# A change to a kernel

A Trainium2 kernel in raw Bass. Each change is traced through the code before it is run; then its result is given, and at the end why.

## The inputs

From the reference program:

~~~python
D_MODEL = 2048
BATCH = 1
SEQ = 256
DEPTH = 1
HEAD_DIM = 128
N_ATT_HEADS = 8
N_KV_GROUPS = 2
HEADS_PER_GROUP = N_ATT_HEADS // N_KV_GROUPS
ATT_WIDTH = N_ATT_HEADS * HEAD_DIM
KV_WIDTH = N_KV_GROUPS * HEAD_DIM
N_CONV_GROUPS = 8
CONV_WIDTH = N_CONV_GROUPS * HEAD_DIM
MIX_WIDTH = ATT_WIDTH + CONV_WIDTH
N_MIX_GROUPS = N_ATT_HEADS + N_CONV_GROUPS
N_BRANCH = 3
CMP_BLOCK = 32
CMP_STRIDE = 16
CMP_HIDDEN = 512
SLC_BLOCK = 64
N_SELECT = 16
WINDOW = 512
Q_BLOCK = 128
CONV_K = 3
PEER_HEADS = 8
N_KEYS = 128
N_EXPERTS = N_KEYS * N_KEYS
PEER_QDIM = 256
PEER_HALF = PEER_QDIM // 2
PEER_TOPK = 16
TOKEN_CHUNK = 128
ALPHA = (2.0 * DEPTH) ** 0.25
BETA = (8.0 * DEPTH) ** -0.25
LN_EPS = 1e-5
RMS_EPS = 1e-6
NEG_INF = -1e30
FORCE_BONUS = 1e4
SPLIT_SIZES = (ATT_WIDTH, KV_WIDTH, KV_WIDTH, KV_WIDTH, KV_WIDTH, KV_WIDTH, KV_WIDTH,
               N_ATT_HEADS * N_BRANCH, CONV_WIDTH, CONV_WIDTH, CONV_WIDTH)
IN_WIDTH = sum(SPLIT_SIZES)
def setup_inputs(seed: int = 0) -> dict:
    key = jax.random.key(seed)
    ks = jax.random.split(key, 24)
    L, D = DEPTH, D_MODEL
    nrm = lambda k, shape, sc: jax.random.normal(k, shape, jnp.float32) * sc
    col_scale = np.concatenate([
        np.ones(ATT_WIDTH), np.ones(KV_WIDTH), np.full(KV_WIDTH, BETA), np.ones(KV_WIDTH),
        np.full(KV_WIDTH, BETA), np.ones(KV_WIDTH), np.full(KV_WIDTH, BETA),
        np.ones(N_ATT_HEADS * N_BRANCH), np.full(CONV_WIDTH, BETA), np.ones(CONV_WIDTH),
        np.ones(CONV_WIDTH)]).astype(np.float32)
    return {
        'x': nrm(ks[0], (BATCH, SEQ, D), 1.0),
        'w_in': nrm(ks[1], (L, D, IN_WIDTH), D ** -0.5) * jnp.asarray(col_scale),
        'cmp_k_pos': nrm(ks[2], (L, CMP_BLOCK, HEAD_DIM), 0.1),
        'cmp_k_w1': nrm(ks[3], (L, CMP_BLOCK * HEAD_DIM, CMP_HIDDEN), (CMP_BLOCK * HEAD_DIM) ** -0.5),
        'cmp_k_b1': nrm(ks[4], (L, CMP_HIDDEN), 0.01),
        'cmp_k_w2': nrm(ks[5], (L, CMP_HIDDEN, HEAD_DIM), CMP_HIDDEN ** -0.5),
        'cmp_v_pos': nrm(ks[6], (L, CMP_BLOCK, HEAD_DIM), 0.1),
        'cmp_v_w1': nrm(ks[7], (L, CMP_BLOCK * HEAD_DIM, CMP_HIDDEN), (CMP_BLOCK * HEAD_DIM) ** -0.5),
        'cmp_v_b1': nrm(ks[8], (L, CMP_HIDDEN), 0.01),
        'cmp_v_w2': nrm(ks[9], (L, CMP_HIDDEN, HEAD_DIM), CMP_HIDDEN ** -0.5),
        'conv_w': nrm(ks[10], (L, CONV_K, CONV_WIDTH), 0.5),
        'head_norm_g': 1.0 + nrm(ks[11], (L, MIX_WIDTH), 0.02),
        'w_out': nrm(ks[12], (L, MIX_WIDTH, D), BETA * MIX_WIDTH ** -0.5),
        'ln1_g': 1.0 + nrm(ks[13], (L, D), 0.02),
        'ln1_b': nrm(ks[14], (L, D), 0.01),
        'w_query': nrm(ks[15], (L, D, PEER_HEADS * PEER_QDIM), D ** -0.5),
        'sub_keys': nrm(ks[16], (L, PEER_HEADS, 2, N_KEYS, PEER_HALF), PEER_HALF ** -0.5),
        'expert_u': nrm(ks[17], (L, N_EXPERTS, D), D ** -0.5),
        'expert_v': nrm(ks[18], (L, N_EXPERTS, D), BETA),
        'ln2_g': 1.0 + nrm(ks[19], (L, D), 0.02),
        'ln2_b': nrm(ks[20], (L, D), 0.01),
    }
def setup_inputs(seed=0):
    import zlib
    import numpy as np
    out = dict(_drawn_inputs(seed))
    spreads = {}
    factors = {'cmp_k_pos': 3.051, 'cmp_k_b1': 31.207, 'cmp_v_b1': 2.96, 'ln2_g': 8.508, 'ln2_b': 16.746}
    for name, (base, spread) in spreads.items():
        noise = np.random.default_rng([zlib.crc32(name.encode()), seed]).standard_normal(out[name].shape)
        drawn = base * np.exp(spread * noise) if base else spread * noise
        out[name] = __import__('jax').numpy.asarray(drawn.astype(out[name].dtype))
    for name, factor in factors.items():
        out[name] = (out[name] * factor).astype(out[name].dtype)
    return out
~~~

## The kernel

This version passes the check below. Parts that the changes do not touch are left out, as marked.

~~~python
import concourse.bass as bass
from concourse import mybir
F32 = mybir.dt.float32
F32R = mybir.dt.float32r
BF16 = mybir.dt.bfloat16
U32 = mybir.dt.uint32
ALU = mybir.AluOpType
ACT = mybir.ActivationFunctionType
AX = mybir.AxisListType
P = 128
D = 2048
SEQ = 256
KC = D // P
# ... lines 14 to 23 left out
NCMP = (SEQ - 32) // 16 + 1
CHID = 512
NKEY = 128
TOPK = 16
NU = 16
RU = 8
RV = 7
# ... lines 31 to 37 stand in the diff
LEAD = 3
G_TOK = 8
NG_T = P // G_TOK
PICKS = (P, P - TOPK)
# ... lines 42 to 48 stand in the diff
QBANK = (4, 2)
SBANK = (7, 6)
ALPHA = 2.0 ** 0.25
SCALE = HD ** -0.5
LN_EPS = 1e-5
RMS_EPS = 1e-6
# ... lines 55 to 90 left out
def build(nc, x, w_in, cmp_k_pos, cmp_k_w1, cmp_k_b1, cmp_k_w2, cmp_v_pos, cmp_v_w1, cmp_v_b1, cmp_v_w2,
          conv_w, head_norm_g, w_out, ln1_g, ln1_b, w_query, sub_keys, expert_u, expert_v, ln2_g, ln2_b, out):
    x_v = x[0].rearrange("(t p) d -> p t d", p=P)
    out_v = out[0].rearrange("(t p) d -> p t d", p=P)
# ... lines 95 to 101 left out
    def at(name, shape, dt, offset=None):
        n = 2 if dt is BF16 else 4
        for s in shape[1:]:
            n *= s
        if offset is None:
            offset, top[0] = top[0], top[0] + (n + 31) // 32 * 32
        assert offset + n <= nc.sbuf_usable_end, name
        return nc.alloc_sbuf_tensor_at(name, shape, dt, offset=offset)
    K = 1024
# ... lines 111 to 119 left out
    oc = o_ring + 16 * K
    top[0] = oc + 128 * K
    xh = at("xh", [P, 2, D], F32, oc + 16 * K)
    mix_hi = at("mix_hi", [P, KC, SEQ], F32R, oc + 32 * K)
    mix_lo = at("mix_lo", [P, KC, SEQ], F32R, oc + 48 * K)
    pos = [oc + 64 * K]
# ... lines 126 to 162 left out
    assert pos[0] <= oc + 96 * K, pos[0] - oc
    pos[0] = oc + 96 * K
# ... lines 165 to 167 left out
    sq = at("sq", [P, 8, SEQ], F32, oc + 108 * K)
    w1_ring = at("w1_ring", [P, 5, 2, CHID], F32, oc + 108 * K)
    blk = at("blk", [P, 32, 30], F32, o_qT)
    blk_hl = at("blk_hl", [P, 2, 32, 64], F32R, oc + 32 * K)
    hraw = at("hraw", [62, 2, CHID], F32, oc + 48 * K)
    hid = at("hid", [32, 2, CHID], F32, oc + 52 * K)
    hidT = at("hidT", [P, 2, 4, 32], F32, oc + 56 * K)
    w2 = at("w2", [P, 2, 4, HD], F32, oc + 58 * K)
    gw_hl = at("gw_hl", [P, KC, 64], F32R, oc + 48 * K)
    gw = at("gw", [P, KC, 24], F32, oc + 52 * K)
    g_raw = at("g_raw", [56, SEQ], F32, oc + 54 * K)
    hT = at("hT", [P, KC, HTW], F32, o_act)
    mixr = at("mixr", [P, KC, P], F32, o_act + 16 * K + 128)
    skeys = at("skeys", [P, 16, P], F32, oc + 64 * K)
    ln_g = at("ln_g", [P, D], F32, oc + 118 * K)
    ln_b = at("ln_b", [P, D], F32, oc + 56 * K)
    wo_ring = at("wo_ring", [P, 4, 4, 512], F32, o_ring)
    wq_ring = [at(f"wq_ring{i}", [P, 4, 4, 512], F32, (oc + 64 * K, oc + 32 * K)[i]) for i in range(2)]
    scores = at("scores", [P, 16, 2, NKEY], F32, oc + 112 * K)
    rpos = [oc + 104 * K]
    def rtmp(name, shape, dt=F32):
# ... lines 189 to 193 left out
        assert rpos[0] <= oc + 112 * K, name
        return t
    rs2 = rtmp("rs2", [P, 2, NKEY])
# ... lines 197 to 205 left out
    gb = rtmp("gb", [2, 2, 2 * NKEY])
    o_lo = top[0]
    w_lo = at("w_lo", [P, RING, 512], F32R)
    eid = at("eid", [P, NU, TOPK], U32, o_lo)
    b_val = at("b_val", [P, NU, TOPK], F32, o_lo + 1 * K)
    b_id = at("b_id", [P, 2, NU, TOPK], F32, o_lo + 2 * K)
    u_dot = at("u_dot", [P, NU, TOPK], F32, o_lo + 4 * K)
    gate = at("gate", [P, NU, TOPK], F32, o_lo + 5 * K)
    n_max = at("n_max", [P, NU], F32, o_lo + 6 * K)
    g_sum = at("g_sum", [P, NU], F32, o_lo + 6 * K + 64)
    g_inv = at("g_inv", [P, NU], F32, o_lo + 6 * K + 128)
    l2st = at("l2st", [P, 2, 4, 6], F32, o_lo + 6 * K + 192)
    l2mv = at("l2mv", [P, 2, 2], F32, o_lo + 6 * K + 384)
    l2rs = at("l2rs", [P, 2], F32, o_lo + 6 * K + 416)
# ... lines 220 to 223 left out
    pickT = at("pickT", [P, 2, 3, P], F32, o_lo + 6 * K + 512)
    hot1 = at("hot1", [P, 2, G_TOK, FD], F32, o_lo + 9 * K + 512)
    hot2 = at("hot2", [P, 2, G_TOK, NKEY], F32, o_act + 8 * K)
    dense0 = at("dense0", [P, FD, P], F32, oc + 96 * K)
    dense1 = [at("dense1a", [P, FA, P], F32, oc + 116 * K), at("dense1b", [P, FD - FA, P], F32, oc + 16 * K)]
    y0 = at("y0", [P, D], F32, oc + 96 * K)
    skT = at("skT", [P, 16, P], F32, oc + 96 * K)
    o_u = o_act + 16 * K + 128
    u_home = [o_u + 16 * K, o_u + 24 * K] + [o_ring + 8 * K * i for i in range(4)] + [o_u, o_u + 8 * K]
    v_home = [oc + 64 * K + 8 * K * i for i in range(4)] + [oc + 32 * K, oc + 40 * K, o_act]
# ... lines 234 to 241 stand in the diff
    iota_row = at("iota_row", [P, FD], F32)
    iota16 = iota_key[:, 0:16]
    eps = at("eps", [P, 2], F32)
    warm = at("warm", [P, 1], F32)
    lnst = at("lnst", [P, 2, 4, 6], F32)
    lnmv = at("lnmv", [P, 2, 2], F32)
# ... lines 248 to 251 left out
    psum_all = nc.alloc_psum_tensor("psum_all", [P, 8, 512], F32)
    bank = [psum_all[:, i, :] for i in range(8)]
    names = """s_ident s_const s_small s_cw2 s_skeys s_lnrow s_ln2row s_out
        tr_done tr_hi tr_lo params_T params_ok s_gw gw_hi_ok gw_ready gate_mm graw_ok gateT_mm gsum_ok gate_sig gates_ok
        blk_raw blk_hi_ok blk_ready hid_mm hraw_ok hsum_mm hid_ready hidT_mm hidT_ok cmp_mm cmp_ok
        hi_done lo_done slot_used acc_act acc_dve
        qk_done biased exps probs_ready pt_done pt_act pt_dve o_done y_att
        squared y_conv norm_mm rms_ok mixf_ready mix_hi_ok mix_ready
# ... lines 260 to 266 stand in the diff
    s_wh = [nc.alloc_semaphore(f"s_wh{i}") for i in range(4)]
    s_w1 = [nc.alloc_semaphore(f"s_w1_{i}") for i in range(5)]
    s_wa = [nc.alloc_semaphore(f"s_wa{i}") for i in range(4)]
# ... lines 270 to 276 stand in the diff
            n *= s
        names_ = "abc"[:len(shape)]
        if len(shape) == 1:
            return bank[i][:, 0:n]
        return bank[i][:, 0:n].rearrange("p (%s) -> p %s" % (" ".join(names_), " ".join(names_)),
                                         **dict(zip(names_, shape)))
# ... lines 283 to 291 left out
        before = [m for m in range(n) if JOBS[m][0] % 2 == JOBS[n][0] % 2]
# ... lines 293 to 303 left out
    def _(sp):
        def load_x(q):
            sp.dma_start(xh[:, :, 512 * q:512 * q + 512], x_v[:, :, 512 * q:512 * q + 512]).then_inc(s_x[q], 16)
        def load_tile(n):
            t, hh = divmod(n, 2)
            g, kind = (t - 2) // 10, kind_of(t)
            rows = slice(8 * hh, 8 * hh + 8)
            if n >= 4:
                sp.wait_ge(S["lo_done"], chunk_end(n - 4))
            if kind in "KV":
                for b in range(2):
                    sp.dma_start(w_ring[:, n % 4, :, 128 * b:128 * b + 128], kv_v["KV".index(kind), g, b][:, rows, :]
# ... lines 316 to 318 left out
            for m in range(2):
                sp.dma_start(w_ring[:, n % 4, 4 * m:4 * m + 4, :], win_v[:, 8 * hh + 4 * m:8 * hh + 4 * m + 4, col:col + 256]
                             ).then_inc(s_w[n % 4], 16)
        for n in range(2):
            for m in range(2):
                load_x(2 * n + m)
                sp.dma_start(w_ring[:, n, 4 * m:4 * m + 4, :], win_v[:, 8 * n + 4 * m:8 * n + 4 * m + 4, KV0:KV0 + 256]
# ... lines 326 to 328 left out
        def load_wq(j, q):
            for n in range(2):
                sp.dma_start(wq_ring[j % 2][:, q, 2 * n:2 * n + 2, :],
                             wq_v[:, 4 * q + 2 * n:4 * q + 2 * n + 2, 512 * j:512 * j + 512]
                             ).then_inc((s_wa, s_wb)[j % 2][q], 16)
        for j in range(4):
            for r in range(4):
                sp.wait_ge(S["lo_done"], chunk_end(2 * TILES + 4 * j + r - 4))
                k = KORD[j][4 * r]
                for m in range(2):
                    sp.dma_start(wo_ring[:, r, 2 * m:2 * m + 2, :],
                                 wout_v[:, k + 2 * m:k + 2 * m + 2, 512 * j:512 * j + 512]).then_inc(s_w[r], 16)
                if j == 2:
                    sp.wait_ge(S["sk_mm"], 4)
                    sp.wait_ge(S["y_conv"], 4)
                    sp.wait_ge(S["norm_mm"], 8)
                    load_wq(0, r)
        sp.wait_ge(S["slot_used"], N_ITEMS)
        sp.dma_start(ln_b[:, :], ln1_b.partition_broadcast(P).rearrange("p a d -> p (a d)")).then_inc(S["s_lnb"], 16)
        for q in range(3):
            load_wq(1, q)
        sp.wait_ge(S["h1_ok"], 1)
        load_wq(1, 3)
        for j in range(2, 4):
# ... lines 353 to 376 stand in the diff
        pool.drain()
        nc.gpsimd.affine_select(out=ident[:, :], in_=ident[:, :], compare_op=ALU.not_equal, fill=1.0,
                                base=0, pattern=[[-1, P]], channel_multiplier=1).then_inc(S["s_ident"], 1)
        small = [
            (prow[40:72, :], cmp_k_pos[0]),
# ... lines 382 to 389 left out
        for dst, src in small:
            pool.dma_start(dst, src).then_inc(S["s_small"], 16)
# ... lines 392 to 404 left out
        nc.gpsimd.iota(iota_key[:, :], [[1, NKEY]], base=0, channel_multiplier=0, **kw)
        nc.gpsimd.iota(iota_row[:, :], [[1, FD]], base=NKEY - FD, channel_multiplier=0, **kw)
# ... lines 407 to 410 left out
        nc.gpsimd.tensor_scalar(distc[:, :, :], distc[:, :, :], -15.5, None, ALU.add)
# ... lines 412 to 442 left out
        def gather_u(n, k):
# ... lines 444 to 450 left out
            if m >= RU:
                pool.wait_ge(S["dots_done"], m - RU + 1)
            nc.gpsimd.indirect_dma_start(out=u_slot[m % RU][:, :], out_offset=None, in_=expert_u[0],
                                         in_offset=bass.IndirectOffsetOnAxis(ap=eid[:, n, k:k + 1], axis=0)
                                         ).then_inc(s_u[m % RU], 16)
        def gather_v(n, k):
            m = TOPK * n + k
            if m == 0:
# ... lines 459 to 468 stand in the diff
                                             bounds_check=ROWS - 1, oob_is_err=False).then_inc(s_v[m % RV], 16)
            else:
                nc.gpsimd.indirect_dma_start(out=v_slot[m % RV][:, :], out_offset=None, in_=expert_v[0], in_offset=src
                                             ).then_inc(s_v[m % RV], 16)
        for m in range(TOPK * AHEAD):
            gather_u(m // TOPK, m % TOPK)
            if m == TOPK * AHEAD - 9:
                for k in range(EARLY_V):
# ... lines 477 to 486 stand in the diff
            gather_v(m // TOPK, m % TOPK)
    @block.tensor
    def _(pe):
        def t_slot(t, c):
            n = T(t, c)
            pe.wait_ge(S["lo_done"], n + 1)
            r = n % RING
            for kk in range(2):
                k = 2 * c + kk
                for b in range(2):
                    o = bank[t % 2][:, 256 * b:256 * b + 256]
                    half = slice(128 * b, 128 * b + 128)
                    if kind_of(t) != "V":
                        w = slice(256 * kk + 128 * b, 256 * kk + 128 * b + 128)
                        pairs = ((w_hi[:, r, w], act_hi[:, k, :]), (w_hi[:, r, w], act_lo[:, k, :]),
                                 (w_lo[:, r, w], act_hi[:, k, :]))
                    else:
                        w = slice(256 * kk, 256 * kk + 256)
# ... lines 505 to 510 left out
        def transpose_unit(u):
# ... lines 512 to 515 left out
            for kk in range(2):
                for t in range(2):
                    col = 128 * (2 * u + kk)
                    ins = nc.tensor.transpose(bank[4 + u % 4][:, 256 * kk + 128 * t:256 * kk + 128 * t + 128],
                                              xh[:, t, col:col + 128], ident[:, :])
# ... lines 521 to 535 left out
        def hid_sum(kv):
            pe.wait_ge(S["hraw_ok"], kv + 1)
            nc.tensor.matmul(bank[(2, 4)[kv]][0:30, :], ident[0:62, 32:62], hraw[0:62, kv, :], start=False, stop=True,
                             skip_group_check=True).then_inc(S["hsum_mm"], 1)
        def hid_transposes():
            pe.wait_ge(S["hid_ready"], 2)
            for kv in range(2):
                for m in range(4):
                    o = bank[5][:, 128 * kv + 32 * m:128 * kv + 32 * m + 30]
                    ins = nc.tensor.transpose(o, hid[0:30, kv, 128 * m:128 * m + 128], ident[0:30, 0:30])
# ... lines 546 to 564 left out
        def gate_transposes():
            pe.wait_ge(S["graw_ok"], 1)
            for t in range(2):
                ins = nc.tensor.transpose(bank[7][:, 64 * t:64 * t + 56], g_raw[0:56, 128 * t:128 * t + 128], ident[0:56, 0:56])
# ... lines 569 to 637 left out
        def query_mm(n, c, k):
            h, ts = JOBS[n]
            j = h // 2
            cols = slice(0 if 0 in ts else P + 2, SEQ + 2 if 1 in ts else P + 2)
# ... lines 642 to 682 left out
        nc.tensor.transpose(bank[2][:, 104:136], lnrow[0:32, :], ident[0:32, 0:32]).then_inc(S["params_T"], 1)
# ... lines 684 to 719 left out
        for j in range(4):
# ... lines 721 to 731 left out
            for i in range(KC):
# ... lines 733 to 738 left out
                if j == 1 and i < 4:
                    for a in range(4):
                        ins = nc.tensor.transpose(bank[2 + i][:, 128 * a:128 * a + 128], skeys[:, 4 * i + a, :], ident[:, :])
# ... lines 742 to 774 left out
        def transpose_stats(t, b):
            pe.wait_ge(S["std_ok"], t + 1)
            pe.wait_ge(S["mean_ok"], t + 1)
            nc.tensor.transpose(bank[b][0:2, 0:P], st2[:, t, :], ident[:, :]).then_inc(S["st_mm"], 1)
# ... lines 779 to 801 left out
                    query_mm(n, c, k)
                if c == 0 and n > 2:
                    scores_of(n - 1)
        scores_of(len(JOBS) - 1)
        def pick_transposes(t):
            pe.wait_ge(S["coef_ok"], (PH, NU - 1)[t])
# ... lines 808 to 814 stand in the diff
            pe.wait_ge(S["hot_ok"], g + 1)
# ... lines 816 to 857 stand in the diff
    def _(act):
        at_item = [0]
        def hi_to(end):
            while at_item[0] < end:
                n = at_item[0]
                key = ORDER[n]
# ... lines 864 to 874 left out
                nc.scalar.activation(w_hi[:, n % RING, :], raw_item(n), ACT.Copy).then_inc(S["hi_done"], 1)
                at_item[0] += 1
        def transpose_hi(u):
            act.wait_ge(S["tr_done"], u + 1)
            nc.scalar.activation(act_hi[:, 2 * u:2 * u + 2, :], bview(4 + u % 4, 2, SEQ), ACT.Copy
                                 ).then_inc(S["tr_hi"], 1)
        def tile_out(t, dst, src, scale=1.0):
            act.wait_ge(S["slot_used"], done(t))
            nc.scalar.activation(dst, src, ACT.Copy, scale=scale).then_inc(S["acc_act"], 1)
        def evict(t):
            g, kind = (t - 2) // 10, kind_of(t)
            if kind == "K":
                tile_out(t, kT[g][:, :, :], bview(t % 2, 2, SEQ))
            if kind == "V":
                tile_out(t, v_sb[g][:, :, :, :].rearrange("p t b c -> p (t b c)"), bank[t % 2][:, :])
            if kind == "Q":
# ... lines 891 to 893 left out
                tile_out(t, qT[:, 2 * p:2 * p + 2, :], bview(t % 2, 2, SEQ), SCALE)
            if kind == "C":
                tile_out(t, c_sb[:, :, :], bview(t % 2, 2, SEQ))
        def block_hi(kv):
            act.wait_ge(S["blk_raw"], kv + 1)
            nc.scalar.activation(blk_hl[:, kv, :, 0:30], blk[:, :, :], ACT.Copy).then_inc(S["blk_hi_ok"], 1)
        def hidden_raw(kv):
            act.wait_ge(S["hid_mm"], kv + 1)
            nc.scalar.activation(hraw[0:62, kv, :], bank[(2, 4)[kv]][0:62, :], ACT.Copy).then_inc(S["hraw_ok"], 1)
# ... lines 903 to 921 left out
        def probs_out(g, r):
            act.wait_ge(S["pt_done"], R * g + r + 1)
            nc.scalar.activation(pT1[:, :, :, :].rearrange("p b c t -> p (b c t)"), bank[4][:, :], ACT.Copy
                                 ).then_inc(S["pt_act"], 1)
        def att_out(g, r):
# ... lines 927 to 929 left out
            nc.scalar.activation(y_sb[:, r, :], bank[6][:, 0:SEQ], ACT.Copy).then_inc(S["y_att"], 1)
# ... lines 931 to 946 left out
        def mix_att(g):
            act.wait_ge(S["mixf_ready"], (1, 2)[g])
            nc.scalar.activation(mix_hi[:, R * g:R * g + R, :], y_sb[:, 0:4, :], ACT.Copy).then_inc(S["mix_hi_ok"], 1)
# ... lines 950 to 961 left out
        nc.scalar.activation(gw_hl[:, :, 0:24], gw[:, :, :], ACT.Copy).then_inc(S["gw_hi_ok"], 1)
        hi_to(20)
        block_hi(1)
        for t in range(2, TILES):
            for c in range(8):
# ... lines 967 to 969 left out
                if (t, c) == (3, 7):
                    act.wait_ge(S["gate_mm"], 1)
                    nc.scalar.activation(g_raw[0:56, :], bank[3][0:56, 0:SEQ], ACT.Copy).then_inc(S["graw_ok"], 1)
# ... lines 973 to 1050 left out
        for n in range(4):
            hi_to(O(1, 4 + n))
            act.wait_ge(S["sk_mm"], n + 1)
            nc.scalar.activation(skT[:, 4 * n:4 * n + 4, :].rearrange("p a n -> p (a n)"), bank[2 + n][:, :],
                                 ACT.Copy).then_inc(S["sk_ok"], 1)
        hi_to(N_ITEMS)
        nc.scalar.activation(ident_a[:, :], ident[:, :], ACT.Copy, scale=ALPHA)
        table_of(ACT.Sqrt)
        def row_out(t, k0, k1, b, ready):
            act.wait_ge(S["yt_mm"], ready)
            for k in range(k0, k1):
                ins = nc.scalar.activation(hT[:, k, TCOL[t]], bank[b][:, 128 * (k - k0):128 * (k - k0) + 128], ACT.Copy,
# ... lines 1063 to 1067 left out
        def stats_out(t, b):
            act.wait_ge(S["st_mm"], t + 1)
            nc.scalar.activation(stT[0:2, t, :], bank[b][0:2, 0:P], ACT.Copy).then_inc(S["stT_ok"], 1)
        def query_out(n):
            h, ts = JOBS[n]
            b = h % 2
            cols = slice(0 if 0 in ts else P + 2, SEQ + 2 if 1 in ts else P + 2)
            sem, count = query_done(n)
            act.wait_ge(S[sem], count)
            nc.scalar.activation(qp[:, b, :, cols], psum_all[:, QBANK[b]:QBANK[b] + 2, cols], ACT.Copy
                                 ).then_inc(S["qp_ok"], 1)
        def gb_out(n):
            b = JOBS[n][0] % 2
            act.wait_ge(S["gb_mm"], gb_count(n))
            nc.scalar.activation(gb[0:2, b, :].rearrange("p (c n) -> p c n", c=2),
                                 psum_all[0:2, QBANK[b]:QBANK[b] + 2, 384:512], ACT.Copy).then_inc(S["gb_ok"], 1)
        def score_out(n):
# ... lines 1085 to 1088 left out
            nc.scalar.activation(scores[:, 2 * h + ts[0]:2 * h + ts[-1] + 1, :, :],
                                 bview(SBANK[h % 2], 2, 2, NKEY)[:, ts[0]:ts[-1] + 1, :, :], ACT.Copy
# ... lines 1091 to 1097 left out
        def expo_gate(n):
            act.wait_ge(S["ids_ok"], n + 2)
            nc.scalar.activation(b_val[:, n, :], b_val[:, n, :], ACT.Exp, bias=n_max[:, n:n + 1],
                                 scale=lnrs[:, n // PH:n // PH + 1], accum_out=g_sum[:, n:n + 1]).then_inc(S["exp_ok"], 1)
        def gelu_unit(n):
            act.wait_ge(S["dots_done"], TOPK * (n + 1))
            nc.scalar.activation(u_dot[:, n, :], u_dot[:, n, :], ACT.Gelu_apprx_tanh).then_inc(S["gelu_ok"], 1)
        def diagonals(n):
            act.wait_ge(S["coef_ok"], n + 1)
            if n >= 2:
                act.wait_ge(S["v_used"], TOPK * (n - 1))
            for k in range(TOPK):
                ins = nc.scalar.activation(diag[:, n % 2, k, :], ident[:, :], ACT.Copy, scale=gate[:, n, k:k + 1])
            ins.then_inc(S["diag_ok"], 1)
        def root(t):
            act.wait_ge(S["var2_ok"], t + 1)
            nc.scalar.activation(l2rs[:, t:t + 1], l2mv[:, t, 1:2], ACT.Sqrt, bias=eps2[:, 0:1]
# ... lines 1115 to 1122 left out
        for n in range(2, len(JOBS)):
            query_out(n)
            if 0 in JOBS[n][1]:
                gb_out(n)
            score_out(n)
            if n in (5, 7, 8):
                expo_gate((5, 7, 8).index(n))
                gelu_unit((5, 7, 8).index(n))
# ... lines 1131 to 1143 stand in the diff
            else:
                nc.scalar.activation(dense1[0][:, :, cols].rearrange("p f t -> p t f"), src[:, :, 0:FA], ACT.Copy)
                nc.scalar.activation(dense1[1][:, :, cols].rearrange("p f t -> p t f"), src[:, :, FA:FD], ACT.Copy
                                     ).then_inc(S["dense_ok"], 1)
        def unit(n):
            expo_gate(n)
            gelu_unit(n)
        act.wait_ge(S["eps2_ok"], 1)
        unit(3)
        diagonals(0)
        diagonals(1)
        unit(4)
        diagonals(2)
        unit(5)
        diagonals(3)
        unit(6)
        unit(7)
        diagonals(4)
        unit(8)
        diagonals(5)
        unit(9)
        diagonals(6)
        unit(10)
        picks_out(0)
        unit(11)
        diagonals(7)
# ... lines 1170 to 1181 stand in the diff
    @block.vector
    def _(dve):
        V = nc.vector
        at_item = [0]
        def lo_to(end):
            while at_item[0] < end:
                n = at_item[0]
                dve.wait_ge(S["hi_done"], n + 1)
                V.tensor_tensor(w_lo[:, n % RING, :], raw_item(n), w_hi[:, n % RING, :].bitcast(F32), ALU.subtract
                                ).then_inc(S["lo_done"], 1)
                at_item[0] += 1
        def transpose_lo(u):
            dve.wait_ge(S["tr_hi"], u + 1)
            V.tensor_tensor(act_lo[:, 2 * u:2 * u + 2, :], bview(4 + u % 4, 2, SEQ),
                            act_hi[:, 2 * u:2 * u + 2, :].bitcast(F32), ALU.subtract).then_inc(S["tr_lo"], 1)
        def blocks(kv):
            dve.wait_ge(S["slot_used"], done(kv))
            for g in range(NG):
                for hh in range(2):
                    src = bank[kv][:, 256 * g + 16 * hh:256 * g + 16 * hh + 240].rearrange("p (n s) -> p s n", s=16)
                    add = params[:, 40 + 32 * kv + 16 * hh:56 + 32 * kv + 16 * hh].unsqueeze(2).to_broadcast([P, 16, NCMP])
                    V.tensor_tensor(blk[:, 16 * hh:16 * hh + 16, 15 * g:15 * g + 15], src, add, ALU.add)
            dve.drain().then_inc(S["blk_raw"], 1)
            dve.drain().then_inc(S["acc_dve"], 1)
        def blocks_lo(kv):
            dve.wait_ge(S["blk_hi_ok"], kv + 1)
            V.tensor_tensor(blk_hl[:, kv, :, 32:62], blk[:, :, :], blk_hl[:, kv, :, 0:30].bitcast(F32), ALU.subtract
                            ).then_inc(S["blk_ready"], 1)
            dve.drain()
        def bias(g, r):
            dve.wait_ge(S["qk_done"], R * g + r + 1)
            sl = nslope[:, R * g + r:R * g + r + 1]
            V.scalar_tensor_tensor(sc1[:, :, :], dist1[:, :].unsqueeze(1).to_broadcast([P, 2, 256]), sl,
                                   bview(2, 2, 256), ALU.mult, ALU.add)
            V.scalar_tensor_tensor(sc0[:, :, :], dist0[:, :].unsqueeze(1).to_broadcast([P, 2, 128]), sl,
                                   bview(3, 2, 128), ALU.mult, ALU.add)
            V.scalar_tensor_tensor(scc[:, :, 0:NCMP], distc[:, :, 0:NCMP], sl,
                                   bank[3][:, 256:288].rearrange("p (t n) -> p t n", t=2)[:, :, 0:NCMP],
                                   ALU.mult, ALU.add)
# ... lines 1221 to 1225 left out
            V.tensor_scalar(nmx[:, :], mx[:, :], -1.0, None, ALU.mult).then_inc(S["biased"], 1)
        def scale(g, r):
            dve.wait_ge(S["exps"], R * g + r + 1)
            V.reciprocal(rg[:, :], sums[:, :])
            V.tensor_tensor(scc[:, :, 0:NCMP], scc[:, :, 0:NCMP], validc[:, :, 0:NCMP], ALU.mult)
            dve.drain()
            V.tensor_tensor(rg[:, :], rg[:, :], gates[:, R * g + r, :], ALU.mult)
            dve.drain()
            V.tensor_tensor(sc1[:, :, :], sc1[:, :, :], rg[:, 0:2].unsqueeze(2).to_broadcast([P, 2, 256]), ALU.mult)
            V.tensor_tensor(sc0[:, :, :], sc0[:, :, :], rg[:, 2:4].unsqueeze(2).to_broadcast([P, 2, 128]), ALU.mult)
            V.tensor_tensor(scc[:, :, 0:NCMP], scc[:, :, 0:NCMP],
                            rg[:, 4:6].unsqueeze(2).to_broadcast([P, 2, NCMP]), ALU.mult
                            ).then_inc(S["probs_ready"], 1)
        def probs_out(g, r):
            dve.wait_ge(S["pt_done"], R * g + r + 1)
            V.tensor_copy(pT0[:, :, :], bview(5, 2, 128))
            V.tensor_copy(pTc[0:16, :, :], bank[5][0:16, 256:512].rearrange("p (t n) -> p t n", t=2)
                          ).then_inc(S["pt_dve"], 1)
        def conv_in(t):
            dve.wait_ge(S["slot_used"], done(t))
            dve.wait_ge(S["acc_act"], evicted(t - 1)[1])
            V.tensor_tensor(cu[:, :, 2:SEQ + 2], bview(t % 2, 2, SEQ), c_sb[:, :, :], ALU.mult
                            ).then_inc(S["acc_dve"], 1)
            dve.drain()
        def conv_tap(t, tap):
            g, pair = (t - 2) // 10, (t - 2) % 10 // 8
            for b in range(2):
                w = params[:, 8 * tap + R * g + 2 * pair + b:8 * tap + R * g + 2 * pair + b + 1]
                if tap == 0:
                    V.tensor_scalar(cv[:, b, :], cu[:, b, 0:SEQ], w, None, ALU.mult)
                else:
                    V.scalar_tensor_tensor(cv[:, b, :], cu[:, b, tap:tap + SEQ], w, cv[:, b, :], ALU.mult, ALU.add)
            dve.drain()
        def conv_out(t):
            pair = (t - 2) % 10 // 9
            dve.wait_ge(S["slot_used"], done(t))
            V.tensor_tensor(y_sb[:, 4 + 2 * pair:6 + 2 * pair, :], bview(t % 2, 2, SEQ), cv[:, :, :], ALU.mult)
# ... lines 1263 to 1279 left out
        def out_rows(j):
            acc = (6, 0)[j % 2]
            dve.wait_ge(S["slot_used"], O(j, KC - 1) + 1)
            for b in range(2):
                cols = xh[:, b, 512 * j:512 * j + 512]
# ... lines 1285 to 1308 left out
        for t in range(2, TILES):
            for c in range(8):
                lo_to(T(t, c))
                first = 2 if t < 10 else 5
# ... lines 1313 to 1410 left out
        def last_row(t):
            cols = xh[:, t, 1536:2048]
            V.scalar_tensor_tensor(cols, cols, ALPHA, bank[t][:, :], ALU.mult, ALU.add).then_inc(S["row3_ok"], 1)
            dve.drain()
            V.bn_stats(lnst[:, t, 3, :], cols)
        def mean_of(t):
# ... lines 1417 to 1419 left out
            V.tensor_scalar(st2[:, t, 0:1], lnmv[:, t, 0:1], -1.0, None, ALU.mult).then_inc(S["mean_ok"], 1)
# ... lines 1421 to 1439 left out
        def first_ids():
            dve.wait_ge(S["score_ok"], 1)
            src = scores[:, 0, :, :]
# ... lines 1443 to 1476 left out
        def ids(n):
# ... lines 1478 to 1480 left out
            src = scores[:, 2 * h + t, :, :]
            for a in range(2):
                V.max(t_val[:, a, 0:8], src[:, a, :])
            dve.drain()
            for a in range(2):
                V.max_index(t_idx[:, a, 0:8], t_val[:, a, 0:8], src[:, a, :])
                V.match_replace(rs2[:, a, :], t_val[:, a, 0:8], src[:, a, :], -3.0e38)
# ... lines 1488 to 1493 left out
            V.tensor_tensor(cand[:, :, :], t_val[:, 0, :].unsqueeze(2).to_broadcast([P, 16, 16]),
                            t_val[:, 1, :].unsqueeze(1).to_broadcast([P, 16, 16]), ALU.add)
# ... lines 1496 to 1503 left out
            V.tensor_scalar(n_max[:, n:n + 1], best[:, 0:1], lnrs[:, t:t + 1], -1.0, ALU.mult, ALU.mult)
# ... lines 1505 to 1518 left out
            for a in range(2):
                V.tensor_tensor(eq[:, a, :, :], eq[:, a, :, :],
                                t_idf[:, a, :].unsqueeze(1).to_broadcast([P, TOPK, 16]), ALU.mult)
            dve.drain()
            V.tensor_reduce(b_id[:, :, n, :], eq[:, :, :, :], AX.X, ALU.add)
            dve.drain()
            new = slice(0 if n else 8, TOPK)
            V.scalar_tensor_tensor(eid[:, n, new], b_id[:, 0, n, new], float(NKEY), b_id[:, 1, n, new], ALU.mult, ALU.add
                                   ).then_inc(S["ids_ok"], 1)
        def dot(n, k):
            m = TOPK * n + k
            dve.wait_ge(s_u[m % RU], 16 * (m // RU + 1))
            V.scalar_tensor_tensor(u_slot[m % RU][:, :], u_slot[m % RU][:, :], 1.0, xh[:, n // PH, :], ALU.mult, ALU.mult,
                                   accum_out=u_dot[:, n, k:k + 1]).then_inc(S["dots_done"], 1)
        def gates_of(n):
            dve.wait_ge(S["exp_ok"], n + 1)
            V.reciprocal(g_inv[:, n:n + 1], g_sum[:, n:n + 1])
            dve.wait_ge(S["gelu_ok"], n + 1)
            dve.drain()
            V.scalar_tensor_tensor(b_val[:, n, :], u_dot[:, n, :], g_inv[:, n:n + 1], b_val[:, n, :], ALU.mult, ALU.mult)
            dve.drain()
            V.scalar_tensor_tensor(gate[:, n, :], b_id[:, 0, n, :], float(NKEY - FD) if n < NU - 1 else float(NKEY),
                                   b_val[:, n, :], ALU.is_lt, ALU.mult).then_inc(S["coef_ok"], 1)
        def hot_rows(t, b):
            g, n = NG_T * t + b, PICKS[t]
            cols = slice(G_TOK * b, G_TOK * b + G_TOK)
            if b == 0:
                dve.wait_ge(S["pick_ok"], t + 1)
            if g >= 2:
                dve.wait_ge(S["dense_mm"], g - 1)
            row, key, coef = (pickT[0:n, t, i, cols].unsqueeze(2) for i in range(3))
            V.tensor_tensor(hot1[0:n, g % 2, :, :], iota_row[0:n, :].unsqueeze(1).to_broadcast([n, G_TOK, FD]),
                            row.to_broadcast([n, G_TOK, FD]), ALU.is_equal)
            V.tensor_tensor(hot2[0:n, g % 2, :, :], iota_key[0:n, :].unsqueeze(1).to_broadcast([n, G_TOK, NKEY]),
                            key.to_broadcast([n, G_TOK, NKEY]), ALU.is_equal)
            dve.drain()
            V.tensor_tensor(hot1[0:n, g % 2, :, :], hot1[0:n, g % 2, :, :], coef.to_broadcast([n, G_TOK, FD]), ALU.mult
                            ).then_inc(S["hot_ok"], 1)
        def add_row(m):
            n, k = divmod(m, TOPK)
            dve.wait_ge(s_v[m % RV], 16 * (m // RV + 1))
            V.scalar_tensor_tensor(xh[:, 1, :], v_slot[m % RV][:, :], gate[:, n, k:k + 1], xh[:, 1, :], ALU.mult, ALU.add)
            dve.drain().then_inc(S["v_dve"], 1)
        def stats_of(t):
# ... lines 1563 to 1580 stand in the diff
        token_major(0, 1)
        ids(0)
        for n in range(NU):
            for k in range(TOPK):
                dot(n, k)
                if (n, k) == (0, 1):
                    dve.wait_ge(S["t1_mm"], 4)
                    last_row(1)
                    mean_of(1)
                if (n, k) in IDS_AT:
                    ids(IDS_AT[n, k])
                if (n, k) == (0, 8):
                    inverse_std(1)
                    dve.wait_ge(S["yt_mm"], 9)
# ... lines 1595 to 1613 stand in the diff
                    V.bn_stats(l2st[:, 0, q, :], bank[4 + q][:, :])
# ... lines 1615 to 1631 stand in the diff
        'expert_v', 'ln2_g', 'ln2_b']
def kernel(**inputs):
    import numpy as _np
    import concourse.bacc as _bacc
    from concourse import mybir as _mybir
    from concourse.bass_utils import run_bass_kernel_spmd as _run
# ... lines 1638 to 1643 left out
    out = nc.dram_tensor("out_0_dram", (1, SEQ, D), _mybir.dt.float32, kind="ExternalOutput").ap()
# ... lines 1645 to 1647 left out
~~~

## The check

Each version is built for the chip and then run in the instruction-level simulator with its race detector on. The run must end, and the outputs must be finite and agree with the reference within bounds. A version can fail by a data race, a semaphore race, a deadlock, NaN or inf, wrong values, a read of memory that it has not written, or a refusal by the build. The simulator fills memory that was never written with NaN and refuses most reads of bytes that still belong to an earlier tile.

## Change 1, to the kernel above

~~~diff
--- before.py
+++ after.py
@@ -31,7 +31,9 @@
 AHEAD = 4
 EARLY_V = 4
 PH = 8
-HALF_U = TOPK * PH
+V0_PICKS = TOPK * PH
+PE_PICKS = V0_PICKS + TOPK
+RD = 6
 FD = 40
 FA = 24
 ROWS = (NKEY - FD) * NKEY
@@ -42,7 +44,7 @@
 IDS_AT = {(0, 4): 1, (8, 9): 10, (9, 1): 11, (9, 9): 12, (10, 1): 13, (10, 9): 14, (11, 1): 15}
 IDS_AT.update({(n, 1): n + 1 for n in range(1, 9)})
 HOT0_AT = {12 * TOPK + 11 * b // 4: b for b in range(NG_T)}
-HOT1_AT = 15 * TOPK + 5
+HOT1_AT = {15 * TOPK + 4 + 3 * b // 2: b for b in range(NG_T // 2)}
 HTW = SEQ + 2
 TCOL = (slice(0, P), slice(P + 2, SEQ + 2))
 JOBS = [(0, (0,)), (1, (0,)), (0, (1,)), (1, (1,))] + [(h, (0, 1)) for h in range(2, PH)]
@@ -234,8 +236,9 @@
     u_slot = [at(f"u_slot{i}", [P, D], F32, u_home[i]) for i in range(RU)]
     v_slot = [at(f"v_slot{i}", [P, D], F32, v_home[i]) for i in range(RV)]
     diag = at("diag", [P, 2, TOPK, P], F32, oc + 48 * K)
-    ln2g_sb = at("ln2g_sb", [P, D], F32, oc + 48 * K)
-    ln2b_sb = at("ln2b_sb", [P, D], F32, oc + 56 * K)
+    sum0 = at("sum0", [P, D], F32, oc + 56 * K)
+    ln2g_sb = at("ln2g_sb", [P, D], F32, u_home[6])
+    ln2b_sb = at("ln2b_sb", [P, D], F32, u_home[7])
     ident = at("ident", [P, P], F32)
     ident_a = at("ident_a", [P, P], F32)
     iota_key = at("iota_key", [P, NKEY], F32)
@@ -260,7 +263,7 @@
         row3_ok var_ok std_ok mean_ok st_mm stT_ok yt_mm hT_act hT_dve h1_ok t1_mm s_lnb
         sk_mm sk_ok wq_used q_mm qp_ok gb_mm gb_ok score_mm score_ok
         ids_ok exp_ok dots_done gelu_ok coef_ok diag_ok v_used v_dve eps2_ok var2_ok std2_ok
-        pick_mm pick_ok hot_ok dense_mm dense_ok dense_used t0_sum t1_sum final_ok""".split()
+        t0_part part_ok pick_mm pick_ok hot_ok dense_mm dense_ok dense_used t0_sum t1_sum final_ok""".split()
     S = {n: nc.alloc_semaphore(n) for n in names}
     s_w = [nc.alloc_semaphore(f"s_w{i}") for i in range(4)]
     s_x = [nc.alloc_semaphore(f"s_x{i}") for i in range(4)]
@@ -270,7 +273,7 @@
     s_wb = [nc.alloc_semaphore(f"s_wb{i}") for i in range(4)]
     s_u = [nc.alloc_semaphore(f"s_u{i}") for i in range(RU)]
     s_v = [nc.alloc_semaphore(f"s_v{i}") for i in range(RV)]
-    s_d = [nc.alloc_semaphore(f"s_d{i}") for i in range(RU)]
+    s_d = [nc.alloc_semaphore(f"s_d{i}") for i in range(RD)]
     def bview(i, *shape):
         n = 1
         for s in shape:
@@ -353,24 +356,22 @@
             for q in range(4):
                 sp.wait_ge(S["wq_used"], 4 * (j - 2) + q + 1)
                 load_wq(j, q)
-        sp.wait_ge(S["v_used"], HALF_U)
+        for f in range(FD):
+            if f < RD:
+                sp.wait_ge(S["dots_done"], TOPK * NU - RU + f + 1)
+            else:
+                sp.wait_ge(S["dense_used"], f - RD + 1)
+            first = ROWS + NKEY * f
+            sp.dma_start(u_slot[f % RD][:, :], expert_v[0][first:first + NKEY, :]).then_inc(s_d[f % RD], 16)
         for row, src in ((ln2g_sb, ln2_g), (ln2b_sb, ln2_b)):
             sp.dma_start(row[:, :], src.partition_broadcast(P).rearrange("p a d -> p (a d)")
                          ).then_inc(S["s_ln2row"], 16)
-        for f in range(FD):
-            if f < RU:
-                sp.wait_ge(S["dots_done"], TOPK * NU - RU + f + 1)
-            else:
-                sp.wait_ge(S["dense_used"], f - RU + 1)
-            first = ROWS + NKEY * f
-            sp.dma_start(u_slot[f % RU][:, :], expert_v[0][first:first + NKEY, :]).then_inc(s_d[f % RU], 16)
-        for t in range(2):
-            for q in range(4):
-                sp.wait_ge(S["final_ok"], 4 * t + q + 1)
-                sp.dma_start(out_v[:, t, 512 * q:512 * q + 512], (y0[:, 512 * q:512 * q + 512],
-                                                                  xh[:, 1, 512 * q:512 * q + 512])[t]
-                             ).then_inc(S["s_out"], 16)
-        sp.wait_ge(S["s_out"], 16 * 8)
+        sp.wait_ge(S["final_ok"], 1)
+        sp.dma_start(out_v[:, 0, :], y0[:, :]).then_inc(S["s_out"], 16)
+        for q in range(4):
+            sp.wait_ge(S["final_ok"], q + 2)
+            sp.dma_start(out_v[:, 1, 512 * q:512 * q + 512], xh[:, 1, 512 * q:512 * q + 512]).then_inc(S["s_out"], 16)
+        sp.wait_ge(S["s_out"], 16 * 5)
     @block.gpsimd
     def _(pool):
         nc.gpsimd.memset(ident[:, :], 0.0)
@@ -459,10 +460,10 @@
                 pool.wait_ge(S["wq_used"], 12)
             if m == EARLY_V:
                 pool.wait_ge(S["wq_used"], 16)
-            if RV <= m < HALF_U + RV:
+            if RV <= m < PE_PICKS + RV:
                 pool.wait_ge(S["v_used"], m - RV + 1)
-            if m >= HALF_U + RV:
-                pool.wait_ge(S["v_dve"], m - RV - HALF_U + 1)
+            if m >= PE_PICKS + RV:
+                pool.wait_ge(S["v_dve"], m - RV - PE_PICKS + 1)
             src = bass.IndirectOffsetOnAxis(ap=eid[:, n, k:k + 1], axis=0)
             if n < NU - 1:
                 nc.gpsimd.indirect_dma_start(out=v_slot[m % RV][:, :], out_offset=None, in_=expert_v[0], in_offset=src,
@@ -477,10 +478,10 @@
                     gather_v(0, k)
         sent = TOPK * AHEAD
         for m in range(EARLY_V, TOPK * NU):
-            while sent < min(TOPK * NU, TOPK * AHEAD + (m + 1) * 11 // 8):
+            while sent < min(TOPK * NU, TOPK * AHEAD + (m + 1) * 4 // 3):
                 gather_u(sent // TOPK, sent % TOPK)
                 sent += 1
-            if m == HALF_U:
+            if m == PE_PICKS:
                 while sent < TOPK * NU:
                     gather_u(sent // TOPK, sent % TOPK)
                     sent += 1
@@ -808,7 +809,7 @@
             n = PICKS[t]
             units = slice(PH * t, PH * t + n // TOPK)
             for i, src in enumerate((b_id[:, 0, units, :], b_id[:, 1, units, :], b_val[:, units, :])):
-                ins = nc.tensor.transpose(bank[2 + t][0:n, P * i:P * i + P], src.rearrange("p n k -> p (n k)"), ident[:, :])
+                ins = nc.tensor.transpose(bank[(2, 6)[t]][0:n, P * i:P * i + P], src.rearrange("p n k -> p (n k)"), ident[:, :])
             ins.then_inc(S["pick_mm"], 1)
         def dense_rows(t, b):
             g, n = NG_T * t + b, PICKS[t]
@@ -816,42 +817,48 @@
             if g >= 2:
                 pe.wait_ge(S["dense_ok"], g - 1)
             for i in range(G_TOK):
-                ins = nc.tensor.matmul(bank[g % 2][:, FD * i:FD * i + FD], hot2[0:n, g % 2, i, :], hot1[0:n, g % 2, i, :],
+                ins = nc.tensor.matmul(bank[4 * t + g % 2][:, FD * i:FD * i + FD], hot2[0:n, g % 2, i, :], hot1[0:n, g % 2, i, :],
                                        start=True, stop=True, skip_group_check=True)
             ins.then_inc(S["dense_mm"], 1)
         def dense_mm(t, f):
             src = dense0[:, f, :] if t == 0 else dense1[f >= FA][:, f - FA * (f >= FA), :]
             for q in range(4):
-                ins = nc.tensor.matmul(bank[(4 if t == 0 else 0) + q][:, :], src, u_slot[f % RU][:, 512 * q:512 * q + 512],
-                                       start=(t == 1 and f == 0), stop=(f == FD - 1))
+                ins = nc.tensor.matmul(bank[(4 if t == 0 else 0) + q][:, :], src, u_slot[f % RD][:, 512 * q:512 * q + 512],
+                                       start=False, stop=(f == FD - 1))
                 if f == FD - 1:
                     ins.then_inc(S[("t0_sum", "t1_sum")[t]], 1)
-            if t and f < FD - RU:
+            if t and f < FD - RD:
                 ins.then_inc(S["dense_used"], 1)
-        for m in range(HALF_U):
+        for m in range(PE_PICKS):
             n, k = divmod(m, TOPK)
             if k == 0:
                 pe.wait_ge(S["diag_ok"], n + 1)
             if m == 80:
                 pick_transposes(0)
-            if m >= 94 and m % 2 == 0 and m < 94 + 2 * NG_T:
-                dense_rows(0, (m - 94) // 2)
+            if m >= 97 and m % 2 and m < V0_PICKS:
+                dense_rows(0, (m - 97) // 2)
+            if m == V0_PICKS:
+                for q in range(4):
+                    ins = nc.tensor.matmul(bank[4 + q][:, :], ident_a[:, :], xh[:, 0, 512 * q:512 * q + 512],
+                                           start=False, stop=True)
+                ins.then_inc(S["t0_part"], 1)
+                pe.wait_ge(S["dense_ok"], NG_T)
             pe.wait_ge(s_v[m % RV], 16 * (m // RV + 1))
             for q in range(4):
-                ins = nc.tensor.matmul(bank[4 + q][:, :], diag[:, n % 2, k, :], v_slot[m % RV][:, 512 * q:512 * q + 512],
-                                       start=(m == 0), stop=False)
+                ins = nc.tensor.matmul(bank[(4 if n < PH else 0) + q][:, :], diag[:, n % 2, k, :],
+                                       v_slot[m % RV][:, 512 * q:512 * q + 512], start=(m in (0, V0_PICKS)), stop=False)
             ins.then_inc(S["v_used"], 1)
-        for q in range(4):
-            nc.tensor.matmul(bank[4 + q][:, :], ident_a[:, :], xh[:, 0, 512 * q:512 * q + 512], start=False, stop=False)
+        pe.wait_ge(S["part_ok"], 1)
         pick_transposes(1)
         for b in range(NG_T):
             dense_rows(1, b)
+        pe.wait_ge(S["dense_ok"], 2 * NG_T)
+        for q in range(4):
+            nc.tensor.matmul(bank[4 + q][:, :], ident[:, :], sum0[:, 512 * q:512 * q + 512], start=True, stop=False)
         for f in range(FD + LEAD):
             if f < FD:
-                pe.wait_ge(s_d[f % RU], 16 * (f // RU + 1))
+                pe.wait_ge(s_d[f % RD], 16 * (f // RD + 1))
                 dense_mm(0, f)
-            if f == LEAD:
-                pe.wait_ge(S["dense_ok"], 2 * NG_T)
             if f >= LEAD:
                 dense_mm(1, f - LEAD)
     @block.scalar
@@ -1131,13 +1138,13 @@
         def picks_out(t):
             act.wait_ge(S["pick_mm"], t + 1)
             n = PICKS[t]
-            nc.scalar.activation(pickT[0:n, t, :, :].rearrange("p a t -> p (a t)"), bank[2 + t][0:n, 0:3 * P], ACT.Copy
+            nc.scalar.activation(pickT[0:n, t, :, :].rearrange("p a t -> p (a t)"), bank[(2, 6)[t]][0:n, 0:3 * P], ACT.Copy
                                  ).then_inc(S["pick_ok"], 1)
         def dense_out(t, b):
             g = NG_T * t + b
             act.wait_ge(S["dense_mm"], g + 1)
             cols = slice(G_TOK * b, G_TOK * b + G_TOK)
-            src = bview(g % 2, G_TOK, FD)
+            src = bview(4 * t + g % 2, G_TOK, FD)
             if t == 0:
                 nc.scalar.activation(dense0[:, :, cols].rearrange("p f t -> p t f"), src, ACT.Copy
                                      ).then_inc(S["dense_ok"], 1)
@@ -1170,12 +1177,19 @@
         for b in range(NG_T):
             if b in (6, 12):
                 unit(11 + b // 6)
+            if b == 10:
+                diagonals(8)
             dense_out(0, b)
+        act.wait_ge(S["t0_part"], 1)
+        for q in range(4):
+            ins = nc.scalar.activation(sum0[:, 512 * q:512 * q + 512], bank[4 + q][:, :], ACT.Copy)
+        ins.then_inc(S["part_ok"], 1)
         unit(14)
+        expo_gate(15)
         picks_out(1)
         for b in range(NG_T):
-            if b == 11:
-                unit(15)
+            if b == NG_T // 2:
+                gelu_unit(15)
             dense_out(1, b)
         for t in range(2):
             root(t)
@@ -1563,18 +1577,10 @@
             dve.drain()
             V.bn_aggr(l2mv[:, t, :], l2st[:, t, :, :])
             dve.drain().then_inc(S["var2_ok"], 1)
-        def norm_out(t, src, dst):
+        def root_inverse(t):
             dve.wait_ge(S["std2_ok"], t + 1)
             V.reciprocal(l2rs[:, t:t + 1], l2rs[:, t:t + 1])
             dve.drain()
-            for q in range(4):
-                cols = slice(512 * q, 512 * q + 512)
-                V.scalar_tensor_tensor(dst[:, cols], src(q), l2mv[:, t, 0:1], ln2g_sb[:, cols], ALU.subtract, ALU.mult)
-                dve.drain()
-                V.scalar_tensor_tensor(dst[:, cols], dst[:, cols], l2rs[:, t:t + 1], ln2b_sb[:, cols], ALU.mult, ALU.add
-                                       ).then_inc(S["final_ok"], 1)
-        def right_cols(q):
-            return xh[:, 1, 512 * q:512 * q + 512]
         V.memset(eps2[:, :], LN_EPS).then_inc(S["eps2_ok"], 1)
         first_ids()
         dve.wait_ge(S["s_lnb"], 16)
@@ -1595,19 +1601,20 @@
                     for half in range(2):
                         token_major(1, half)
                     dve.drain().then_inc(S["h1_ok"], 1)
-                if n and k == (10 if n < NU - 1 else 3):
+                if n and k == (10 if n < NU - 1 else 2):
                     gates_of(n - 1)
                 m = TOPK * n + k
                 if m in HOT0_AT:
                     hot_rows(0, HOT0_AT[m])
-                if m >= HOT1_AT:
-                    hot_rows(1, m - HOT1_AT)
-        gates_of(NU - 1)
-        for b in range(TOPK * NU - HOT1_AT, NG_T):
+                if m in HOT1_AT:
+                    hot_rows(1, HOT1_AT[m])
+        for b in range(NG_T // 2, NG_T):
             hot_rows(1, b)
         V.tensor_scalar(xh[:, 1, :], xh[:, 1, :], ALPHA, None, ALU.mult)
         dve.drain()
-        for m in range(HALF_U, TOPK * NU):
+        for m in range(PE_PICKS, TOPK * NU):
+            if m == PE_PICKS + TOPK:
+                gates_of(NU - 1)
             if m == TOPK * NU - 10:
                 for q in range(4):
                     dve.wait_ge(S["t0_sum"], q + 1)
@@ -1615,17 +1622,27 @@
                 stats_of(0)
             if m == TOPK * NU - 8:
                 dve.wait_ge(S["s_ln2row"], 32)
-                norm_out(0, lambda q: bank[4 + q][:, :], y0)
+                root_inverse(0)
+                V.scalar_tensor_tensor(y0[:, :], psum_all[:, 4:8, :].rearrange("p a b -> p (a b)"), l2mv[:, 0, 0:1],
+                                       ln2g_sb[:, :], ALU.subtract, ALU.mult)
+                dve.drain()
+                V.scalar_tensor_tensor(y0[:, :], y0[:, :], l2rs[:, 0:1], ln2b_sb[:, :], ALU.mult, ALU.add
+                                       ).then_inc(S["final_ok"], 1)
             if m == TOPK * NU - 3:
-                for q in range(4):
-                    dve.wait_ge(S["t1_sum"], q + 1)
-                    V.tensor_tensor(right_cols(q), right_cols(q), bank[q][:, :], ALU.add)
+                dve.wait_ge(S["t1_sum"], 4)
+                V.tensor_tensor(xh[:, 1, :], xh[:, 1, :], psum_all[:, 0:4, :].rearrange("p a b -> p (a b)"), ALU.add)
                 dve.drain()
             add_row(m)
         for q in range(4):
-            V.bn_stats(l2st[:, 1, q, :], right_cols(q))
+            V.bn_stats(l2st[:, 1, q, :], xh[:, 1, 512 * q:512 * q + 512])
         stats_of(1)
-        norm_out(1, right_cols, xh[:, 1, :])
+        root_inverse(1)
+        for q in range(4):
+            cols = slice(512 * q, 512 * q + 512)
+            V.scalar_tensor_tensor(xh[:, 1, cols], xh[:, 1, cols], l2mv[:, 1, 0:1], ln2g_sb[:, cols], ALU.subtract, ALU.mult)
+            dve.drain()
+            V.scalar_tensor_tensor(xh[:, 1, cols], xh[:, 1, cols], l2rs[:, 1:2], ln2b_sb[:, cols], ALU.mult, ALU.add
+                                   ).then_inc(S["final_ok"], 1)
     block_cm.__exit__(None, None, None)
 _INS = ['x', 'w_in', 'cmp_k_pos', 'cmp_k_w1', 'cmp_k_b1', 'cmp_k_w2', 'cmp_v_pos', 'cmp_v_w1', 'cmp_v_b1',
         'cmp_v_w2', 'conv_w', 'head_norm_g', 'w_out', 'ln1_g', 'ln1_b', 'w_query', 'sub_keys', 'expert_u',
~~~

### Trace

Step 1. The hunks in order.
- Constants: HALF_U=128 becomes V0_PICKS=128 and PE_PICKS=144; RD=6 is added.
- HOT1_AT goes from the number 245 to a dict: 244, 245, 247, 248, 250, 251, 253, 254 for b=0..7.
- SBUF: sum0 is new at oc+56K; ln2g_sb and ln2b_sb move to u_home[6] and u_home[7].
- Semaphores: t0_part and part_ok are new; s_d shrinks to six.
- SP: the expert rows use six slots and the ln2 rows load after them. The v_used wait goes. The output becomes 1+4 DMAs.
- Pool: the v_used/v_dve switch moves to 144, the u pace rises from 11/8 to 4/3, and the flush is at m==PE_PICKS.
- PE: picks of t=1 use bank 6, dense rows of t=1 use banks 4 and 5, and unit 8 goes to banks 0-3. The first half's sum is closed and later reloaded from sum0.
- ACT: diagonals(8), the sum0 copy, an early expo_gate(15), and a moved gelu_unit(15).
- DVE: root_inverse, gates_of(14) at k==2, HOT1_AT as a dict, gates_of(15) inside the add loop, whole-row final operations.

Step 2. sum0 against diag. diag takes 2*16*128*4 = 16 KiB from oc+48K, so sum0 (8 KiB at oc+56K) covers diag index 1. The last user of index 1 is unit 7, m=112..127. ACT writes sum0 after `act.wait_ge(S["t0_part"], 1)`, and that increment sits on a matmul issued after m=127. The Trainium skill's TensorE page says matmuls complete in program order, so the reads are over. Unit 8 uses index 0, below oc+56K, so the buffer closes.

Step 3. Banks at m=128. Dense rows of t=0 are written in banks 0 and 1 at m=97, 99, ..., 127, which is 16 rows. Unit 8 then starts banks 0-3 with start=True. Could ACT still be reading bank 0 or 1? `pe.wait_ge(S["dense_ok"], NG_T)` holds PE until all 16 copies are done. Bank 2 held the t=0 picks, and ACT copied them before any dense_out. Closed.

Step 4. Banks 4-7 for t=1. The picks (bank 6) and dense rows (banks 4, 5) follow `pe.wait_ge(S["part_ok"], 1)`. The sum0 reload uses start=True after dense_ok 32, and dense_mm(0, f) then adds with start=False. dense_mm(1, f) adds to banks 0-3, whose bits were set from m=128. The accumulation flags (Trainium skill, PSUM page) are sound.

Step 5. Can PE pass m=128? It needs dense_ok 16, hence hot_rows(0,15) at dot 192+165//4 = 233. With PE held at m=127 for hot_ok 16, v_used is 127, so gather_v passes up to m=133 and blocks at 134. Before that block, `sent` reaches 64 + 135*4//3 = 244, so u rows to 243 can go out as dots advance. Dot 233 is supplied. ACT's unit(13) needs dots_done 224, also supplied. diagonals(8) needs coef_ok 9 (dot 154) and v_used 112; row 12, which needs dense_out(0,10), comes only at m=121. No cycle here.

Step 6. The middle of the v stream: hot_rows(0,8) at dot 214 waits dense_mm 7, whose row 6 is issued at m=109 and needs v rows to 108. gather_v(108) follows u row 63+109*4//3 = 208, which waits dots_done 201. DVE reaches that before dot 214, so this trip moves too.

Step 7. The end of the PE stream against hot_rows(1,0). In the DVE loop, `dot(n, k)` precedes `if m in HOT1_AT: hot_rows(1, HOT1_AT[m])`. At m=244 the dot makes dots_done 245, then hot_rows(1,0) with b==0 executes `dve.wait_ge(S["pick_ok"], t + 1)`, that is pick_ok >= 2. Who supplies 2? ACT's picks_out(1), which waits pick_mm 2. That comes from pick_transposes(1), placed after the whole loop `for m in range(PE_PICKS)`. So PE must first finish m=143, with v rows 142 and 143 landed: `pe.wait_ge(s_v[m % RV], 16 * (m // RV + 1))`.

Step 8. Does Pool deliver rows 142 and 143 with dots_done held at 245? Pool runs its `while sent < min(TOPK * NU, TOPK * AHEAD + (m + 1) * 4 // 3)` before gather_v(m), and gather_u waits `dots_done >= s - 7` for row s.
- m=140: 141*4//3 = 188, sent 252, last row 251, needs dots_done 244. Met.
- m=141: 142*4//3 = 189, sent 253, row 252 needs 245. Met exactly.
- m=142: 143*4//3 = 190, sent 254, row 253 needs 246. Not met.
- m=143 would send rows 254 and 255, needing 247 and 248.
Pool stops on row 253 before issuing gather_v(142).

Step 9. Could row 142 be issued elsewhere? The early gathers cover only k < EARLY_V of unit 0, and `sent` starts at 64, so nothing skips the order. Could dots_done reach 246 otherwise? Only dot(15,5) gives it, behind the DVE's wait in program order. The cycle is: DVE waits pick_ok 2; ACT waits pick_mm 2; PE waits v row 142; Pool waits dots_done 246; DVE owns that increment. Each wait blocks its own stream, so no schedule escapes it.

Step 10. The old numbers as a cross-check. PE ended at m=127, where the pace gave 64+128*11//8 = 240 rows, needing dots_done 232; the old hot_rows(1,0) stood at dot 245. There was slack, and the new PE range, pace and hot position together remove it.

Step 11. Does anything fail sooner? gates_of(14) at dot 242 needs exp_ok and gelu_ok 15 from unit(14), which follows the sum0 copy; t0_part comes at m=128 and needs only dot 233, so it passes. The skill's TRN2 notes allow multi-bank PSUM reads in one instruction, and each new DVE operation has one PSUM tensor. ln2g_sb and ln2b_sb reuse u slots 6 and 7, but SP loads them only after its last dense_used waits, which lie past the stall. The left-out lines of gather_u could only add waits to those printed.

Step 12. The ranking has one certain fault, the four-engine cycle at dot 244 and v row 142, with no race or bad value found before it. The forecast is that the run stops there and never reaches the output DMAs.

Verdict before the run: it deadlocks (chance of passing: 3 in 100).

### Result

The version deadlocked.

~~~text
DeadlockException: Deadlock detected!
simulate(): machine quiescent with 49 timeline(s) still parked — deadlock:
  core 0 I-11646: parked on SemWait { wait: SyncWait { sync_type: semaphore, id: 189, ant_name: Some("pick_ok"), wait_mode: sem_ge_imm, wait_value: Some(2), wait_reg: None }, receive_overhead_ns: 11 }
  core 0 I-2216: parked on SemWait { wait: SyncWait { sync_type: semaphore, id: 177, ant_name: Some("dots_done"), wait_mode: sem_ge_imm, wait_value: Some(246), wait_reg: None }, receive_overhead_ns: 8 }
  core 0 I-413: parked on SemWait { wait: SyncWait { sync_type: semaphore, id: 177, ant_name: Some("dots_done"), wait_mode: sem_ge_imm, wait_value: Some(249), wait_reg: None }, receive_overhead_ns: 0 }
  core 0 I-7436: parked on SemWait { wait: SyncWait { sync_type: semaphore, id: 232, ant_name: Some("s_v2"), wait_mode: sem_ge_imm, wait_value: Some(336), wait_reg: None }, receive_overhead_ns: 29 }
[cut]
~~~

## Trying a fix

Step 7 and step 8 found this cycle. `pick_ok` 2 is the DVE's wait in `hot_rows(1, 0)`, `s_v2` 336 is PE's wait for v row 142, and `dots_done` 246 is Pool's for u row 253. Row 255 precedes v row 143, so the start must follow dot 247.

~~~diff
--- before.py
+++ after.py
@@ -45,5 +45,5 @@
 IDS_AT.update({(n, 1): n + 1 for n in range(1, 9)})
 HOT0_AT = {12 * TOPK + 11 * b // 4: b for b in range(NG_T)}
-HOT1_AT = {15 * TOPK + 4 + 3 * b // 2: b for b in range(NG_T // 2)}
+HOT1_AT = {15 * TOPK + 7 + b: b for b in range(NG_T // 2)}
 HTW = SEQ + 2
 TCOL = (slice(0, P), slice(P + 2, SEQ + 2))
~~~

Dot 247 brings `dots_done` to 248, exactly what u row 255 needs, so Pool can issue v rows 142 and 143 and PE can reach `pick_transposes(1)`. The eight rows fall at 247 to 254, so none is lost past dot 255. Row 7 needs only dense row 5 and its earlier copies, before `gelu_unit(15)`. The risk is a hidden race or build fault in the sum0, bank or final-row code, which the first run never reached. Chance of passing: 83 in 100.

The patched version passed the check.

The run confirms that the cycle is gone and all 16 dense rows of t=1 are made; it was not run on a chip. The patch cures the fault, giving up the earlier start of those rows and the `3 * b // 2` spacing. "must follow dot 247" rests on the pace and the PE order. "which the first run never reached" is false of the `sum0` copy, which precedes `unit(14)`, needed at dot 242. It is also false of unit 8's matmuls into banks 0 to 3, since PE stopped only at m=142, and of the build, which that version had passed before it was run.

## Why change 1 failed

The rule comes from the code: no increment can meet in-order waits that form a ring. The passing kernel also had `pick_transposes(1)` behind PE's loop, but that loop ended at m=127, while its `hot_rows(1, 0)` came after dot 245. The Trainium skill's page on debugging hangs lists unsatisfiable semaphore waits as a cause, so a chip should hang too (not run).

The trace in hindsight. The forecast was right, and steps 7 to 9 decided it. Steps 5 and 6 are borne out as far as the stall: the run got past m=128 and dot 233. Step 1 is false on the pace: 4/3 is less than 11/8, so the u pace falls. Step 10 is false where it counts the pace among the things that remove the slack: the old 11/8 at m=142 would ask for all 256 u rows and `dots_done` 248, so the new pace eases the wait. The longer PE range is enough by itself, since even with `hot_rows(1, 0)` still after dot 245, `dots_done` would be 246 and m=143 needs 248. Step 11 touches the left-out lines of `gather_u`, and the printed 246 fits its visible wait. The ACT link stays unprinted, and the buffer and bank closures of steps 2 to 4 are settled only in the simulator, by the patched version's pass.

To carry over. When a change lengthens a PE loop, alters a prefetch pace or moves a consumer earlier, recompute for the last trip which counter value each in-order queue needs, and compare it with the value held where the consumer first waits on work queued behind that loop.
